# A change to a kernel

A Trainium2 kernel in raw Bass. Each change is traced through the code before it is run; then its result is given, and at the end why.

## The inputs

From the reference program:

~~~python
D_MODEL = 1024
BATCH = 1
SEQ = 256
DEPTH = 1
CHUNK = 64
N_HEADS_A = 4
HEAD_DIM_A = 64
WIDTH_A = N_HEADS_A * 2 * HEAD_DIM_A
Q_BLOCK = 128
N_HEADS_B = 8
HEAD_DIM_B = 64
WIDTH_B = N_HEADS_B * HEAD_DIM_B
N_PREV_CHUNKS = 8
REL_CLIP = 128
IN_COLS = 3 * WIDTH_A + 3 * WIDTH_B + 2 * D_MODEL
N_EXPERTS = 32
TOP_K = 4
D_FF = 1024
SWIGLU_ALPHA = 1.702
SWIGLU_LIMIT = 7.0
EXPERT_BLOCK = 128
DEEPNORM_ALPHA = (2 * DEPTH) ** 0.25
DEEPNORM_BETA = (8 * DEPTH) ** -0.25
LN_EPS = 1e-5
DEPTH_2 = 2
CONV_DIM = D_MODEL // 2
CONV_WIDTH = 3
HG_HEADS = 4
HG_DK = 128
HG_DV = (D_MODEL // 2) // HG_HEADS
HG_FDIM = HG_HEADS * HG_DK
HG_WIDTH = HG_HEADS * HG_DV
SB_HEADS = 16
SB_HEAD_DIM = D_MODEL // SB_HEADS
SB_WIDTH = SB_HEADS * SB_HEAD_DIM
D_FF_2 = 4 * D_MODEL
N_EVEN = (DEPTH_2 + 1) // 2
N_ODD = DEPTH_2 // 2
AB_IN = 3 * CONV_DIM + 2 * HG_FDIM + 2 * HG_WIDTH
AB_MIX = CONV_DIM + HG_WIDTH
EPS = 1e-6
_drawn_inputs = setup_inputs
def setup_inputs(seed=0):
    out = dict(first_inputs(seed))
    for name, value in second_inputs(seed + 1).items():
        if name != "x":
            out[name + "_2"] = value
    return out
def setup_inputs(seed=0):
    import zlib
    import numpy as np
    out = dict(_drawn_inputs(seed))
    spreads = {}
    factors = {'b_gate': 8.0,
     'lambda_q1': 24.707,
     'lambda_k1': 3.845,
     'lambda_q2': 4.682,
     'lambda_k2': 6.963,
     'subln_w': 5.234,
     'rel_bias': 8.0,
     'w_branch_b': 2.9,
     'b_router': 8.0,
     'b_exp_in': 8.0,
     'b_exp_out': 8.0,
     'norm_mix_2': 4.687,
     'norm_mlp_2': 23.16,
     'hg_norm_2': 64.0,
     'lb_logits_2': 7.597,
     'q_norm_2': 200.0,
     'k_norm_2': 200.0,
     'w_qkv_2': 8.0,
     'w_out_c_2': 8.0}
    for name, (base, spread) in spreads.items():
        noise = np.random.default_rng([zlib.crc32(name.encode()), seed]).standard_normal(out[name].shape)
        drawn = base * np.exp(spread * noise) if base else spread * noise
        out[name] = __import__('jax').numpy.asarray(drawn.astype(out[name].dtype))
    for name, factor in factors.items():
        out[name] = (out[name] * factor).astype(out[name].dtype)
    return out
~~~

## The kernel

This version passes the check below. Parts that the changes do not touch are left out, as marked.

~~~python
import math
from contextlib import ExitStack
import concourse.bass as bass
import concourse.mybir as mybir
F32 = mybir.dt.float32
F32R = mybir.dt.float32r
I32 = mybir.dt.int32
ALU = mybir.AluOpType
ACT = mybir.ActivationFunctionType
AX = mybir.AxisListType.X
ds = bass.ds
P = 128
D = 1024
# ... lines 14 to 16 left out
COLS = 512
# ... lines 18 to 22 left out
EPS_LN = 1e-5
EPS_RMS = 1e-6
SCALE = 64 ** -0.5
HA, DA = 4, 64
# ... lines 27 to 31 left out
E = 32
# ... lines 33 to 35 left out
class Core:
# ... lines 37 to 43 left out
    def sem(self, name):
        return self.ctx.enter_context(self.nc.semaphore(name))
class Stream:
    def __init__(self, c, name, slots):
        self.slots = slots
        self.arrived = [c.sem(f"{name}arrived{s}") for s in range(len(slots))]
        self.used = c.sem(name + "used")
# ... lines 51 to 56 left out
def make_experts(c):
# ... lines 58 to 71 left out
    halves = c.sb("moe_halves", [P, RING, BIG_CHUNK], ctx=c.moe)
# ... lines 73 to 82 left out
def make(nc, ctx, dram):
    c = Core(nc, ctx, dram)
    c.ident = c.sb("ident", [P, P])
# ... lines 86 to 92 left out
    c.mv = c.sb("mv", [P, TT, 2])
    c.rv = c.sb("rv", [P, TT])
    c.rs = c.sb("rs", [P, TT])
    c.spill = c.sb("spill", [1, PASSES * E + 1], I32)
    c.psum = ctx.enter_context(nc.psum_tensor("banks", [P, 8, COLS], F32))
    c.bank = [c.psum[:, b, :] for b in range(8)]
    c.arrived = [c.sem(f"arrived{s}") for s in range(RING)]
    c.high_ready = c.sem("high_ready")
    c.low_ready = c.sem("low_ready")
    c.used = c.sem("used")
    c.rv_ready = c.sem("rv_ready")
    c.rs_ready = c.sem("rs_ready")
# ... lines 105 to 121 left out
def load_chunk(c, sp, n, slot, src, whole=False):
    if not isinstance(n, int) or n >= RING:
        sp.wait_ge(c.used if whole else c.low_ready, n - RING + 1)
    sp.dma_start(c.raw[:, slot], src).then_inc(c.arrived[slot], 16)
def split_high(c, act, n, lap, slot):
    act.wait_ge(c.arrived[slot], lap * 16)
    if not isinstance(n, int) or n >= RING:
        act.wait_ge(c.used, n - RING + 1)
    act.activation(c.wh[:, slot], c.raw[:, slot], ACT.Copy).then_inc(c.high_ready, 1)
# ... lines 131 to 134 left out
def multiply_last(c, pe, n, slot, k0, banks, xh=None, xl=None, long=False):
    xh, xl = xh or c.xth, xl or c.xtl
    pe.wait_ge(c.low_ready, n + 1)
    for m in range(len(banks)):
        toks = slice(m * P, m * P + P)
        for k in range(CK):
            for j, (x, w) in enumerate(((xh, c.wh), (xh, c.wl), (xl, c.wh))):
                mm = pe.matmul(banks[m][:, :], x[:, k0 + k, toks], w[:, slot, k], start=False,
                               stop=k == CK - 1 and j == 2, skip_group_check=long)
        if m < len(banks) - 1:
            mm.then_inc(c.tile_used, 1)
    mm.then_inc(c.used, 1)
def multiply_rows(c, pe, n, slot, k0, banks, first, last, xh=None, xl=None, long=False, turn=None):
    xh, xl = xh or c.xth, xl or c.xtl
    pe.wait_ge(c.low_ready, n + 1)
    for k in range(CK):
        if turn is not None and k % 2 == 0:
            pe.wait_ge(c.xl_ready, turn + (k0 + k) // 2 + 1)
        for m in range(len(banks)):
            toks = slice(m * P, m * P + P)
            for j, (x, w) in enumerate(((xh, c.wh), (xh, c.wl), (xl, c.wh))):
                mm = pe.matmul(banks[m][:, :], x[:, k0 + k, toks], w[:, slot, k],
                               start=first and k == 0 and j == 0, stop=last and k == CK - 1 and j == 2,
                               skip_group_check=long)
    mm.then_inc(c.used, 1)
def multiply_tile(c, pe, n, slot, k0, bank, m, first, done):
    pe.wait_ge(c.low_ready, n + 1)
    toks = slice(m * P, m * P + P)
    for k in range(CK):
        for j, (x, w) in enumerate(((c.xth, c.wh), (c.xth, c.wl), (c.xtl, c.wh))):
            mm = pe.matmul(bank[:, :], x[:, k0 + k, toks], w[:, slot, k], start=first and k == 0 and j == 0,
                           stop=k == CK - 1 and j == 2, skip_group_check=True)
    mm.then_inc(done, 1)
def multiply_cols(c, pe, n, slot, k0, banks, first, last, xh=None, xl=None, turn=None):
    xh, xl = xh or c.xth, xl or c.xtl
    pe.wait_ge(c.low_ready, n + 1)
    for k in range(CK):
        if turn is not None and k % 2 == 0:
            pe.wait_ge(c.xl_ready, turn + (k0 + k) // 2 + 1)
        for b in range(COLS // P):
            out = banks[b // 2][:, (b % 2) * S:(b % 2) * S + S]
            cols = slice(b * P, b * P + P)
            for j, (w, x) in enumerate(((c.wh, xh), (c.wh, xl), (c.wl, xh))):
                mm = pe.matmul(out, w[:, slot, k, cols], x[:, k0 + k, :],
                               start=first and k == 0 and j == 0 and b % 2 == 0,
                               stop=last and k == CK - 1 and j == 2, skip_group_check=True)
    mm.then_inc(c.used, 1)
def linked(c, dve, ins):
    c.chain += 1
    ins.then_inc(c.vec_step, 1)
    dve.wait_ge(c.vec_step, c.chain)
def root_act(c, act, v):
    act.wait_ge(c.rv_ready, v + 1)
    act.activation(c.rs[:, :], c.rv[:, :], ACT.Sqrt).then_inc(c.rs_ready, 1)
def layer_norm_dve(c, dve, v, x, gain, shift):
# ... lines 190 to 197 left out
    dve.reciprocal(c.rv[:, :], c.rv[:, :]).then_inc(c.rv_ready, 1)
    for m in range(TT):
        last = dve.scalar_tensor_tensor(x[:, m], x[:, m], c.mv[:, m, 0:1], gain, ALU.subtract, ALU.mult)
    linked(c, dve, last)
    dve.wait_ge(c.rs_ready, v + 1)
    for m in range(TT):
        last = dve.scalar_tensor_tensor(x[:, m], x[:, m], c.rs[:, m:m + 1], shift, ALU.mult, ALU.add)
# ... lines 205 to 219 left out
def turn_act(c, act, v, banks, kt=KT, at=0):
    for b in range(kt // 2):
        act.wait_ge(c.turned, v + b + 1)
        act.activation(c.xth[:, at + 2 * b:at + 2 * b + 2, :], banks[b][:, :].rearrange("p (k s) -> p k s", k=2),
                       ACT.Copy).then_inc(c.xh_ready, 1)
# ... lines 225 to 227 left out
        part = slice(at + 2 * b, at + 2 * b + 2)
# ... lines 229 to 236 left out
        self.layer, self.first, self.count, self.bank = layer, first, count, bank
        self.chunks = PANEL * count
        self.W = c.chunk
# ... lines 240 to 243 left out
        self.rows = rows
# ... lines 245 to 249 left out
def ada_source(c, layer, j):
    return rows_cols(c.dram["ada_w_2"][layer], j % 2 * 512, j // 2 * COLS)
GROUP = 32
def mod_chunk(c, pe, part, j):
# ... lines 254 to 256 left out
    pe.wait_ge(c.arrived[n % RING], (n // RING + 1) * 16)
    mod_product(c, pe, part, j, c.raw[:, n % RING]).then_inc(c.used, 1)
def mod_product(c, pe, part, j, rows):
    p, h = j // PANEL, j % PANEL
    for k in range(CK):
        mm = pe.matmul(c.bank[part.bank][k * GROUP:k * GROUP + GROUP, :],
                       c.silu[:, h * CK + k, PANELS - 1 - p:PANELS - 1 - p + GROUP],
                       rows[:, k], start=j == 0,
                       stop=j == part.chunks - 1, skip_group_check=True)
    return mm
# ... lines 267 to 273 left out
def mod_passed(c, eng, split_ready, part):
    eng.wait_ge(c.used, part.W + part.chunks - part.early)
    eng.sem_inc(split_ready, part.chunks - part.early)
# ... lines 277 to 280 left out
def mod_bias_dve(c, dve, part):
    dve.wait_ge(c.folded, part.number)
    dve.wait_ge(part.loaded, 16)
    dve.tensor_tensor(part.rows, c.bank[part.bank][0:part.count, :], part.rows, ALU.add).then_inc(part.done, 1)
# ... lines 285 to 297 left out
def mod_store_act(c, act, part):
    act.wait_ge(part.done, 1)
    row = part.layer * PANELS + part.first
    act.dma_start(c.mod_rows[row:row + part.count, :], part.rows).then_inc(c.mod_stored, 16)
# ... lines 302 to 306 left out
def phase_in(c):
    nc, d = c.nc, c.dram
    W = c.chunk
    panels = 10
    after = panels * 2
# ... lines 312 to 340 left out
    with ExitStack() as local, nc.Block() as block:
# ... lines 342 to 349 left out
        def _(sp):
# ... lines 351 to 359 left out
            for n in range(LOADED):
                if n == 1:
                    sp.wait_ge(norm_loaded, 32)
                if n == 2:
                    sp.wait_ge(c.rs_ready, 1)
# ... lines 365 to 380 left out
        def _(pool):
            pool.memset(c.ident[:, :], 0.0).then_inc(ident_step, 1)
# ... lines 383 to 418 left out
            pool.sem_inc(c.bias_ready, 1)
# ... lines 420 to 422 left out
            pool.sem_inc(c.bias_ready, 1)
# ... lines 424 to 449 left out
        def _(dve):
# ... lines 451 to 459 left out
            dve.reciprocal(c.rv[:, :], c.rv[:, :]).then_inc(c.rv_ready, 1)
            dve.wait_ge(norm_loaded, 32)
            for m in range(TT):
                linked(c, dve, dve.scalar_tensor_tensor(c.x[:, m], c.x[:, m], c.mv[:, m, 0:1], gain[:, :],
                                                        ALU.subtract, ALU.mult))
                if m == 0:
                    dve.wait_ge(c.rs_ready, 1)
# ... lines 467 to 508 left out
            dve.sem_inc(gates_ready, 1)
# ... lines 510 to 531 left out
def phase_attend(c):
# ... lines 533 to 549 left out
    with ExitStack() as local:
# ... lines 551 to 559 left out
        ss = c.sb("ss", [P, TT, HA], ctx=local)
        part = c.first_part = ModPart(c, 0, 0, FIRST_MOD, 7, c.va[0:FIRST_MOD, 0, :], a[:, 0].rearrange("p j s -> p (j s)"), "mod0a_")
        W, after = part.W, part.chunks
# ... lines 563 to 573 left out
        def _(pe):
            def scores(u):
# ... lines 576 to 579 left out
                for j in range(2):
                    half = slice(j * 64, j * 64 + 64)
                    out = c.bank[2 * (u % 2) + j][:, 0:S]
                    mm = pe.matmul(out, qk[half, 0, h, m * P:m * P + P], qk[half, 1, h, :],
                                   start=True, stop=True)
                mm.then_inc(scored, 1)
# ... lines 586 to 594 left out
            def mix(u):
# ... lines 596 to 599 left out
                for j in range(1 if u < diff else 2):
                    for k in range(TT):
                        wt = at[:, u % 2, (2 * j + k) * P:(2 * j + k) * P + P]
                        if u < diff:
                            mm = pe.matmul(c.bank[6][:, 0:P], wt, c.va[:, k, h * P:h * P + P],
                                           start=k == 0, stop=k == 1)
                        else:
                            v0 = (2 * h + j) * 64
                            mm = pe.matmul(c.bank[6][:, j * 64:j * 64 + 64], wt, c.vb[:, k, v0:v0 + 64],
                                           start=k == 0, stop=k == 1)
                mm.then_inc(mixed, 1)
# ... lines 611 to 632 left out
        def _(act):
# ... lines 634 to 636 left out
            def exps(u):
                act.wait_ge(maxed, u + 1)
                for j in range(2):
                    x = act.activation(e[:, u % 2, j], s[:, u % 2, j], ACT.Exp, bias=nmax[:, u % 2, j:j + 1],
                                       accum_out=total[:, u % 2, j:j + 1])
                x.then_inc(exped, 1)
            def key(u):
# ... lines 644 to 647 left out
                act.activation(at[:, u % 2, 0:w], c.bank[4 + u % 2][:, 0:w], ACT.Copy).then_inc(keyed, 1)
            for u in range(units + 1):
                if u < units:
                    exps(u)
                if u == units - 1:
                    act.sem_inc(c.high_ready, part.chunks)
                    split_high(c, act, W + after, (W + after) // RING + 1, after % RING)
                if u == units:
                    act.wait_ge(sub_rv, 1)
                    act.activation(ss[:, :, :], ss[:, :, :], ACT.Sqrt).then_inc(sub_rs, 1)
# ... lines 658 to 665 left out
        def _(dve):
            dve.wait_ge(c.bias_ready, 1)
            def bias(u):
# ... lines 669 to 700 left out
            def norm_a(step):
# ... lines 702 to 705 left out
                elif step == 2:
                    linked(c, dve, dve.tensor_scalar(ss[:, :, :], ss[:, :, :], 1.0 / 128, EPS_LN, ALU.mult, ALU.add))
                    dve.reciprocal(ss[:, :, :], ss[:, :, :]).then_inc(sub_rv, 1)
# ... lines 709 to 712 left out
            for u in range(units + 2):
# ... lines 714 to 717 left out
                if u == units + 1:
                    dve.sem_inc(c.low_ready, part.chunks)
# ... lines 720 to 742 left out
def phase_merge(c):
    nc, d = c.nc, c.dram
    W = c.chunk
    after = 8
    rest = PANELS - FIRST_MOD
    w_out = d["w_out"][0]
    st, it = c.moe_ring, c.items
# ... lines 750 to 766 left out
    with ExitStack() as local:
# ... lines 768 to 776 left out
        before = c.sb("before", [P, P], ctx=local)
# ... lines 778 to 788 left out
        part = ModPart(c, 0, FIRST_MOD, rest, 3, gb[0:rest, 0, :], gb[:, 1, :], "mod0b_")
        V = part.W + part.chunks
        @block.sync
        def _(sp):
            def expert(n):
                layer, e, which = first_chunks()[n]
                w = d["w_exp_in" if layer == 1 else "w_exp_out"][0, e]
                sp.dma_start(st.slots[n], (first_rows if layer == 1 else second_rows)(w, which)
                             ).then_inc(st.arrived[n], 16)
# ... lines 798 to 834 left out
        def _(act):
# ... lines 836 to 846 left out
            act.activation(wrh[:, :, :], wr[:, :, :], ACT.Copy).then_inc(router_split, 1)
# ... lines 848 to 860 left out
            act.activation(lt[:, :], c.bank[0][0:E, 0:S], ACT.Copy).then_inc(logits_kept, 1)
# ... lines 862 to 866 left out
        def _(dve):
# ... lines 868 to 882 left out
            for m in range(TT):
                linked(c, dve, gated(mg[:, m, 0:COLS], m, c.bank[m][:, :], slice(0, COLS)))
                dve.tensor_tensor(mg[:, m, 0:COLS], mg[:, m, 0:COLS], mg[:, m, COLS:D], ALU.add).then_inc(merged, 1)
            dve.wait_ge(merged, 2)
            for m in range(TT):
# ... lines 888 to 893 left out
                dve.tensor_tensor(mg[:, m, COLS:D], mg[:, m, COLS:D], gb[:, m, :], ALU.add).then_inc(merged, 1)
# ... lines 895 to 906 left out
            def stats(m):
                linked(c, dve, dve.bn_aggr(c.mv[:, m, :], c.stats[:, m].rearrange("p a b -> p (a b)")))
                linked(c, dve, dve.tensor_scalar(c.rv[:, m:m + 1], c.mv[:, m, 1:2], EPS_LN, None, ALU.add))
                dve.reciprocal(c.rv[:, m:m + 1], c.rv[:, m:m + 1]).then_inc(c.rv_ready, 1)
# ... lines 911 to 918 left out
            dve.wait_ge(c.rs_ready, 2)
# ... lines 920 to 926 left out
            dve.wait_ge(c.rs_ready, 3)
# ... lines 928 to 985 left out
        def _(pe):
# ... lines 987 to 1021 left out
            for k in range(KT):
                for j, (w, x) in enumerate(((wrh, c.xth), (wrl, c.xth), (wrh, c.xtl))):
                    mm = pe.matmul(c.bank[0][0:E, 0:S], w[:, k, :], x[:, k, :],
                                   start=k == 0 and j == 0, stop=k == KT - 1 and j == 2)
            mm.then_inc(logits_done, 1)
            pe.wait_ge(logits_kept, 1)
            for m in range(TT):
                mm = pe.transpose(c.bank[0][:, S + m * E:S + m * E + E], lt[:, m * P:m * P + P], c.ident[0:E, 0:E])
            mm.then_inc(logits_done, 1)
# ... lines 1031 to 1040 left out
ITEM = 6
FIRST = 4
SECONDS = 2
FRONT = 2
HALF = 64
FF = 1024
def first_rows(w, k):
    return w[ds(k * 2 * P, 2 * P), :].rearrange("(p r) n -> p (r n)", r=2)
def second_rows(w, j):
# ... lines 1050 to 1052 left out
        def sem(signal):
            return c.sem("item_" + signal)
# ... lines 1055 to 1083 left out
def gather_pe(c, pe, it, n, par, count):
    pe.wait_ge(it.chosen, n + 1)
    wide = count * CAP
    for g in range(2):
        bank = c.bank[hid_banks(c, par) + g]
        for k in range(CK):
            kk = g * CK + k
            rows = slice(kk // 2 * 2 * P + kk % 2, kk // 2 * 2 * P + kk % 2 + 2 * P - 1, 2)
            for m in range(TT):
                mm = pe.matmul(bank[:, k * wide:k * wide + wide], c.x[:, m, rows],
                               c.choice[:, m, 0:count, :].rearrange("p a s -> p (a s)"),
                               start=m == 0, stop=m == TT - 1)
        mm.then_inc(it.gathered, 1)
# ... lines 1097 to 1110 left out
def turn_back_pe(c, pe, it, seq, par):
    pe.wait_ge(it.weighed, seq + 1)
    for m in range(TT):
        t = pe.transpose(c.bank[hid_banks(c, par) + 1][:, m * P:m * P + P], c.weighed[:, m, :], c.ident[:, :])
# ... lines 1115 to 1119 left out
def first_layer_pe(c, st, pe, k, slot, laps, par, own):
    pe.wait_ge(st.arrived[slot], laps)
    for r in range(2):
        for pn in range(2):
            for half in range(2):
                at = r * 2 * FF + half * FF + pn * COLS
                mm = pe.matmul(c.bank[hid_banks(c, par) + pn][half * HALF:half * HALF + HALF, :],
# ... lines 1127 to 1135 stand in the diff
                           st.slots[slot][:, at:at + COLS], start=j == 0 and r == 0, stop=j == SECONDS - 1 and r == 3,
                           skip_group_check=True)
    mm.then_inc(st.used, 1)
def turn_hidden_pe(c, pe, it, seq, par):
    pe.wait_ge(it.gate_kept, seq + 1)
    pe.wait_ge(it.up_kept, seq + 1)
    for q in range(KT):
        pn, at = q // CK, q % CK
# ... lines 1144 to 1153 stand in the diff
                           start=False, stop=False, skip_group_check=True)
    mm.then_inc(it.combined, 1)
def keep_gate_act(c, st, act, it, seq, par, used):
    act.wait_ge(st.used, used)
# ... lines 1158 to 1163 left out
def sigmoid_act(c, act, it, seq):
    act.wait_ge(it.glu_ready, seq + 1)
    act.activation(c.sig[:, :, :], c.gate_half[:, :, :], ACT.Sigmoid, scale=1.702).then_inc(it.sig_ready, 1)
# ... lines 1167 to 1170 left out
def swiglu_dve(c, st, dve, it, seq, par, expert, free):
# ... lines 1172 to 1178 left out
    turned = c.psum[:, b0:b0 + 2, :].rearrange("p b (j x) -> p (b j) x", j=CK)
    def bias(at):
        return c.bias_in[:, ds(expert * 16 + at, 8)].unsqueeze(2).to_broadcast([P, 8, CAP])
    dve.wait_ge(it.turned, seq + 2)
    step(dve.tensor_tensor(c.gate_half[:, :, :], turned[:, :, 0:CAP], bias(0), ALU.add))
    dve.tensor_scalar(c.gate_half[:, :, :], c.gate_half[:, :, :], 7.0, None, ALU.min).then_inc(it.glu_ready, 1)
    step(dve.tensor_tensor(c.up_half[:, :, :], turned[:, :, CAP:SLOTS], bias(8), ALU.add))
# ... lines 1186 to 1190 left out
    dve.wait_ge(st.used, free)
# ... lines 1192 to 1194 left out
EXPERT_SLOTS = 10
BIG_CHUNK = 2 * CK * COLS
CYCLE = 10
# ... lines 1198 to 1204 left out
def first_chunks():
    turn = [(layer, 2 - layer, which) for layer, which in order_of(True)]
    return ([(1, 0, k) for k in range(FIRST)] + turn)[:EXPERT_SLOTS]
def phase_experts(c):
    nc, d = c.nc, c.dram
    W = c.chunk
    w1, w2 = d["w_exp_in"][0], d["w_exp_out"][0]
    st, it = c.moe_ring, c.items
# ... lines 1213 to 1223 left out
    c.ln2 = c.sb("ln2", [P, 2, D], ctx=c.exp)
    c.ln2_loaded = c.sem("ln2_loaded")
    def laps(lap, u, j):
        return lap * (16 * CYCLE * ITEM // EXPERT_SLOTS) + 16 * ((u * ITEM + FIRST + j) // EXPERT_SLOTS + 1)
    def slot(u, j):
        return (u * ITEM + FIRST + j) % EXPERT_SLOTS
    def used(seq, j):
        return seq * ITEM + (FIRST + j + 1)
    def turns(eng, body):
        with eng.Fori(0, E // CYCLE) as i:
            for u in range(CYCLE):
                body(i * CYCLE + u, i, u, True, True)
    ahead, last = E - 2, E - 1
    first_of_last = used(ahead, FIRST - 1)
    second_of_ahead = used(ahead, FIRST + SECONDS - 1)
    second_of_last = used(last, SECONDS - 1)
    def pair(lap, u):
# ... lines 1241 to 1246 stand in the diff
        bias_out = [t[0:E, :, :].rearrange("p a s -> p (a s)") for t in (c.gate_half, c.up_half)]
        weight_t = c.sb("weight_t", [E, S], ctx=local)
        @block.sync
        def _(sp):
            load_spill(sp, "sp")
            def turn(seq, lap, u, more, later):
                for j, (layer, which) in enumerate(order_of(more, later)):
                    if isinstance(seq, int) and used(seq, j) <= EXPERT_SLOTS:
                        continue
# ... lines 1256 to 1263 stand in the diff
                for u in range(CYCLE):
                    turn(i * CYCLE + u, i, u, True, True)
            for u in range(E % CYCLE):
# ... lines 1267 to 1269 left out
        def _(act):
# ... lines 1271 to 1274 left out
            for j, name in enumerate(("ln2_g", "ln2_b")):
                act.dma_start(c.ln2[:, j, :], d[name][0].partition_broadcast(P)).then_inc(c.ln2_loaded, 16)
            act.wait_ge(weight_turned, 1)
            act.copy(weight_t[:, :], c.bank[6][0:E, 0:S]).then_inc(weight_kept, 1)
            def turn(seq, lap, u, more, later):
                par = u % 2
                keep_gate_act(c, st, act, it, seq, par, seq * ITEM + FIRST)
                if par and more:
                    keep_low_act(c, act, it, pair(lap, u + 1), 1 - par, 2)
                sigmoid_act(c, act, it, seq)
                keep_back_act(c, act, it, seq, par)
                keep_y_act(c, st, act, it, seq, par, used(seq, FRONT + SECONDS - 1))
            turns(act, turn)
            keep_gate_act(c, st, act, it, ahead, 0, ahead * ITEM + FIRST)
# ... lines 1289 to 1296 left out
        def _(dve):
# ... lines 1298 to 1301 left out
            def turn(seq, lap, u, more, later):
# ... lines 1303 to 1310 left out
                if not par and later:
                    dve.wait_ge(it.gathered, pair(lap, u) * 2 + 2)
# ... lines 1313 to 1321 left out
        def _(pe):
            for started in (it.turned, it.combined):
                pe.sem_inc(started, 1)
# ... lines 1325 to 1342 left out
            def turn(seq, lap, u, more, later):
                par = u % 2
                if par and more:
                    gather_pe(c, pe, it, pair(lap, u + 1), 1 - par, 2)
                turn_hidden_pe(c, pe, it, seq, par)
                if par and more:
                    rows_ready(pe, it, pair(lap, u + 1))
                for j, (layer, which) in enumerate(order_of(more)):
                    if layer == 1:
                        if which == FIRST - 1:
                            combine_pe(c, pe, it, seq, par)
                        first_layer_pe(c, st, pe, which, slot(u, j), laps(lap, u, j), 1 - par, 1 - par)
                    else:
                        if which == 0:
                            pe.wait_ge(it.hidden, seq + 1)
                            turn_back_pe(c, pe, it, seq, par)
                        second_layer_pe(c, st, pe, which, slot(u, j), laps(lap, u, j), par)
            turns(pe, turn)
            lap = E // CYCLE
            turn_hidden_pe(c, pe, it, ahead, 0)
            for k in range(FIRST):
# ... lines 1364 to 1366 left out
                first_layer_pe(c, st, pe, k, slot(0, k), laps(lap, 0, k), 1, 1)
            for j in range(SECONDS):
                second_layer_pe(c, st, pe, j, slot(0, FIRST + j), laps(lap, 0, FIRST + j), 0)
                if j == 0:
                    turn_hidden_pe(c, pe, it, last, 1)
            pe.wait_ge(it.hidden, last + 1)
            turn_back_pe(c, pe, it, last, 1)
# ... lines 1374 to 1381 stand in the diff
    w1, w2 = d["w_exp_in"][0], d["w_exp_out"][0]
    st = Stream(c, "spill_", c.moe_ring.slots[0:SPILL_SLOTS])
    it = c.items
    def items(eng, name, body):
        count = eng.alloc_register("spill_seq_" + name)
        eng.reg_mov(count, E)
        with eng.If(c.any_spill[name]):
            with eng.Fori(1, PASSES) as b:
                with eng.Fori(0, E) as e:
                    flag = eng.value_load(c.spill[0:1, ds(b * E + e, 1)], min_val=0, max_val=1)
                    with eng.If(flag):
                        seq = eng.snap(count, min_val=E, max_val=E + S * TOPK // CAP - 1)
                        body(seq, b * E + e, e)
# ... lines 1395 to 1405 stand in the diff
    def gathers(seq):
        return seq + (E // 2 - E)
    def used(seq, n):
        return seq * ITEM + (SPILL_SLOTS + n - E * ITEM)
    def spill_sp(sp):
        def body(seq, item, e):
            for j in range(ITEM):
                w = (w1 if j < FIRST else w2)[ds(e, 1)].rearrange("a r c -> (a r) c")
                sp.wait_ge(st.used, used(seq, j + 1 - SPILL_SLOTS))
                sp.dma_start(st.slots[j % SPILL_SLOTS], first_rows(w, j) if j < FIRST else second_rows(w, j - FIRST)
                             ).then_inc(st.arrived[j % SPILL_SLOTS], 16)
        items(sp, "sp", body)
    def spill_act(act):
        def body(seq, item, e):
# ... lines 1420 to 1423 left out
            keep_y_act(c, st, act, it, seq, 0, used(seq, ITEM))
# ... lines 1425 to 1435 left out
    def spill_pe(pe):
        pe.sem_inc(st.used, SPILL_SLOTS)
# ... lines 1438 to 1454 left out
def high(c, act, n):
    split_high(c, act, n, n // RING + 1, n % RING)
def gain_dve(c, dve, layer, j):
    dve.wait_ge(c.norm_loaded, 64)
    dve.wait_ge(c.mod_kept, layer + 1 if j == 0 else 2 * layer + 1)
    linked(c, dve, dve.scalar_tensor_tensor(c.gain_cols[:, :], mod_cols(c, layer, 3 * j + 1), 1.0,
                                            c.norm_cols[:, layer, j, :], ALU.add, ALU.mult))
def mod_cols(c, layer, vector):
    return c.mod_cols[:, layer, vector * KT:vector * KT + KT]
def modulate_act(c, act, v, banks, layer, j, parts=range(KT // 2)):
    shift = mod_cols(c, layer, 3 * j)
    for b in parts:
        act.wait_ge(c.turned, v + b + 1)
        for k in (2 * b, 2 * b + 1):
            h = act.activation(c.ht[:, k, :], banks[b][:, k % 2 * S:k % 2 * S + S], ACT.Identity,
                               bias=shift[:, k:k + 1], scale=c.gain_cols[:, k:k + 1])
# ... lines 1471 to 1473 left out
        part = slice(2 * b, 2 * b + 2)
# ... lines 1475 to 1481 left out
def make_second(c):
# ... lines 1483 to 1486 left out
    c.ss = c.sb("ss2", [P, TT], ctx=c.two)
    c.half_ss = c.sb("half_ss", [P, 2, TT], ctx=c.two)
    c.first_ss = c.sb("first_ss", [P, TT], ctx=c.two)
    c.x_ready = c.sem("x_ready")
# ... lines 1491 to 1494 left out
def norm_stats_dve(c, dve, v, m, halves):
    for h in range(2):
        st = dve.bn_stats(c.stats[:, m, h, :], halves[h])
    linked(c, dve, st)
    linked(c, dve, dve.bn_aggr(c.mv[:, m, :], c.stats[:, m].rearrange("p a b -> p (a b)")))
    linked(c, dve, dve.tensor_scalar(c.rv[:, m:m + 1], c.mv[:, m, 1:2], EPS_LN, None, ALU.add))
    dve.reciprocal(c.rv[:, m:m + 1], c.rv[:, m:m + 1]).then_inc(c.rv_ready, 1)
def norm_apply_dve(c, dve, v, m, source, gain, shift):
    linked(c, dve, dve.scalar_tensor_tensor(c.x[:, m].rearrange("p (h n) -> p h n", h=2), source, c.mv[:, m, 0:1],
                                            gain.rearrange("p (h n) -> p h n", h=2), ALU.subtract, ALU.mult))
    dve.wait_ge(c.rs_ready, v + 1)
    dve.scalar_tensor_tensor(c.x[:, m], c.x[:, m], c.rs[:, m:m + 1], shift, ALU.mult, ALU.add).then_inc(c.x_ready, 1)
def root_tile_act(c, act, v, m):
    act.wait_ge(c.rv_ready, v + 1)
    act.activation(c.rs[:, m:m + 1], c.rv[:, m:m + 1], ACT.Sqrt).then_inc(c.rs_ready, 1)
def square_tile_act(c, act, m, junk, ready):
    act.wait_ge(c.x_ready, ready)
    act.activation(junk[:, m], c.x[:, m], ACT.Square, accum_out=c.ss[:, m:m + 1]).then_inc(c.squared, 1)
def rms_tile_dve(c, dve, m, squared):
    dve.wait_ge(c.squared, squared)
    linked(c, dve, dve.tensor_scalar(c.ss[:, m:m + 1], c.ss[:, m:m + 1], 1.0 / D, EPS_RMS, ALU.mult, ALU.add))
    dve.reciprocal(c.rv[:, m:m + 1], c.ss[:, m:m + 1]).then_inc(c.rv_ready, 1)
def diag_tile_dve(c, dve, v, m):
    dve.wait_ge(c.rs_ready, v + 1)
    dve.tensor_scalar(c.diag[:, m, :], c.ident[:, :], c.rs[:, m:m + 1], None, ALU.mult).then_inc(c.h_ready, 1)
# ... lines 1520 to 1529 left out
BEFORE = 4
# ... lines 1531 to 1583 left out
def halves(t, w):
# ... lines 1585 to 1626 left out
def scale_dve(c, dve, l):
# ... lines 1628 to 1631 left out
    dve.tensor_tensor(halves(c.qq[l % 2][:, :, :], w)[:, :, 1], halves(c.q[:, :, :], w)[:, :, 1],
                      halves(c.dd[l % 2], w)[:, :, 1], ALU.mult)
    dve.tensor_tensor(halves(c.kk[l % 2][:, :, :], w)[:, :, 0], halves(c.key[:, :, :], w)[:, :, 0],
                      halves(c.dd[l % 2], w)[:, :, 0], ALU.mult).then_inc(c.scaled, 1)
def phase_project_ab(c):
    nc, d = c.nc, c.dram
    W = c.chunk
    ring = c.moe_ring
# ... lines 1640 to 1642 left out
        return c.bank[at:at + 2]
    spill_sp, spill_act, spill_dve, spill_pe = spill_bodies(c)
    c.moe_summed = c.sem("moe_summed")
    lns = 3
# ... lines 1647 to 1652 stand in the diff
    sigmoid_ready = c.sem("hg_sigmoid")
# ... lines 1654 to 1660 stand in the diff
    c.ya = c.sb("ya", [P, 4, S], ctx=cm)
    c.q = c.sb("q", [P, HG, S], ctx=cm)
    c.f = c.sb("f", [P, HG, S], ctx=cm)
    c.v = c.sb("v", [P, TT, D2], ctx=cm)
# ... lines 1665 to 1672 left out
    part = c.scan_part = ModPart(c, 1, 0, SCAN_MOD, 7, mod_rows[:, :], c.kk[1][:, 0:2].rearrange("p h s -> p (h s)"),
                                 "mod1a_")
    part.early = BEFORE
    part.W = c.chunk + 2 * panels
    junk = c.ht[:, :, :].rearrange("p (m k) s -> p m (k s)", m=TT)
    def free(place):
        return E * ITEM - (E * ITEM - 1 - place) % EXPERT_SLOTS
    block = c.block
# ... lines 1681 to 1691 stand in the diff
            gate_load(c, sp, 0)
            load_static(c, sp, RING, 2 * panels + RING)
        @block.gpsimd
        def _(pool):
            pool.wait_ge(c.moe_summed, 2)
# ... lines 1697 to 1717 left out
                pool.memset(t[:, :, :], 0.0).then_inc(c.zeroed, 1)
            pool.wait_ge(conv_done, 1)
            for t in c.qq:
                pool.memset(t[:, :, :], 0.0).then_inc(c.zeroed, 1)
# ... lines 1722 to 1734 stand in the diff
            with nc.allow_non_contiguous_dma(reason="3072 numbers, once"):
                act.dma_start(c.conv[:, :, :], d["conv_w_2"][0].rearrange("w (k p) -> p w k", p=P)
                              ).then_inc(conv_loaded, 16)
                act.dma_start(c.lb_in[:, :, :], d["lb_logits_2"].rearrange("r (k p) -> p r k", p=P)
                              ).then_inc(conv_loaded, 16)
            for n in range(AHEAD, 10):
                high(c, act, W + n)
            act.wait_ge(c.lb_step, 1)
            act.activation(c.lb[:, :, :], c.lb[:, :, :], ACT.Exp).then_inc(c.lb_exp, 1)
            for n in range(10, 2 * panels):
                high(c, act, W + n)
# ... lines 1746 to 1749 left out
            for h in range(HG):
                act.activation(c.key[:, h], c.f[:, h], ACT.Identity, bias=c.lb2[:, 1, h:h + 1],
                               scale=c.lb2[:, 2, h:h + 1])
            for h in range(HG):
                x = act.activation(c.f[:, h], c.f[:, h], ACT.Ln, bias=c.lb2[:, 0, h:h + 1], scale=c.lb2[:, 1, h:h + 1])
            x.then_inc(c.forget, 1)
            act.wait_ge(c.used, W + 12)
            act.activation(c.hg[:, :, :], c.psum[:, 0:2, :], ACT.Sigmoid).then_inc(sigmoid_ready, 1)
            for l in (1, 2):
                decay_act(c, act, l)
# ... lines 1760 to 1773 stand in the diff
            low(c, dve, W)
            halve_dve(c, dve, 16, (0, 1))
            low(c, dve, W + 1)
            halve_dve(c, dve, 16, (2, 3))
            for p in range(panels):
                for n in range(2 * p + 2, min(2 * p + 4, 2 * panels)):
# ... lines 1780 to 1799 left out
                for b in range(2):
# ... lines 1801 to 1805 left out
                    elif p == 2:
                        last = dve.tensor_tensor(c.ac[:, tiles, :], wide, c.ac[:, tiles, :], ALU.mult)
                    elif kinds[p] == "T":
                        last = dve.tensor_copy(outs[p][:, tiles, :], wide)
                    elif p == 6:
# ... lines 1811 to 1814 left out
                if p == 2:
# ... lines 1816 to 1822 left out
                            last = dve.scalar_tensor_tensor(c.ya[:, k, back:S], c.ac[:, k, 0:S - back],
                                                            c.conv[:, 2 - back, k:k + 1], c.ya[:, k, back:S],
                                                            ALU.mult, ALU.add)
                        linked(c, dve, last)
# ... lines 1827 to 1836 stand in the diff
                    pe.wait_ge(evacuated, p - 1)
                for h in range(2):
                    n = W + 2 * p + h
                    if p == 0:
# ... lines 1841 to 1844 left out
def phase_recur(c):
    nc, d = c.nc, c.dram
    W = c.chunk + PANEL * SCAN_MOD - BEFORE
# ... lines 1848 to 1857 left out
    with ExitStack() as local:
# ... lines 1859 to 1861 left out
        part = c.scan_part
# ... lines 1863 to 1865 left out
        def _(sp):
            load_static(c, sp, RING, part.chunks - BEFORE + 4 + LOADED)
# ... lines 1868 to 1874 left out
        def _(act):
# ... lines 1876 to 1880 left out
            act.activation(c.xth[:, 0:4, :], c.ya[:, :, :], ACT.Copy).then_inc(ya_split, 1)
# ... lines 1882 to 1884 left out
            act.activation(kk0[:, :, :].rearrange("p h s -> p (h s)").rearrange("p (m n) -> p m n", m=TT),
                           c.psum[:, 4:6, :], ACT.Square).then_inc(out_step, 1)
# ... lines 1887 to 1896 left out
        def _(dve):
# ... lines 1898 to 1930 left out
            dve.reciprocal(sq[:, :, :], sq[:, :, :]).then_inc(out_step, 1)
# ... lines 1932 to 1951 left out
        def _(pe):
            def pairs(l):
# ... lines 1954 to 1958 left out
                for m in range(TT if l < levels - 1 else 1):
                    for h in range(HG):
                        m2 = m if l < levels - 1 else 1
                        mm = pe.matmul(c.bank[2 * (l % 2) + m][:, h * P:h * P + P], k[:, h, m * P:m * P + P],
                                       q[:, h, m2 * P:m2 * P + P], start=True, stop=True)
                mm.then_inc(c.paired, 1)
            def sums(l):
                pe.wait_ge(masked, l + 1)
                for m in range(TT if l < levels - 1 else 1):
                    for h in range(HG):
                        m2 = m if l < levels - 1 else 1
                        mm = pe.matmul(c.bank[4 + m2][:, h * P:h * P + P],
# ... lines 1971 to 1973 left out
                mm.then_inc(summed, 1)
# ... lines 1975 to 1992 left out
def add_first_dve(c, dve, used, banks, gate):
# ... lines 1994 to 1996 left out
        last = dve.tensor_tensor(c.x[:, m, 0:COLS], c.x[:, m, 0:COLS], c.h[:, m, 0:COLS], ALU.add)
    last.then_inc(c.x_ready, 1)
def gate_tile_dve(c, dve, m, banks, gate):
    linked(c, dve, dve.tensor_tensor(c.h[:, m, COLS:D], banks[m], gate[:, COLS:D], ALU.mult))
def add_tile_dve(c, dve, m):
    dve.tensor_tensor(c.x[:, m, COLS:D], c.x[:, m, COLS:D], c.h[:, m, COLS:D], ALU.add).then_inc(c.x_ready, 1)
# ... lines 2003 to 2006 left out
def factor_dve(c, dve, site, m):
# ... lines 2008 to 2010 left out
    dve.reciprocal(c.rv[:, m:m + 1], c.rv[:, m:m + 1]).then_inc(c.rv_ready, 1)
# ... lines 2012 to 2025 left out
def squares_act(c, act, site, junk):
    v, seen = FIRST_RMS + TT + TT * site, SEEN + SEEN_EACH * site
    act.wait_ge(c.x_ready, seen + 1)
# ... lines 2029 to 2031 left out
    for m in range(TT):
        act.wait_ge(c.x_ready, seen + 2 + m)
# ... lines 2034 to 2043 left out
def phase_mlp(c, layer):
    nc, d = c.nc, c.dram
    W = c.chunk
# ... lines 2047 to 2051 left out
    with ExitStack() as local:
# ... lines 2053 to 2073 left out
        def _(act):
            modulate_act(c, act, turn, c.bank[4:8], layer, 1)
            act.sem_inc(c.relu_ready, 2) if layer == 0 else None
            def quarter(i, more):
# ... lines 2078 to 2081 left out
                for p in range(2):
# ... lines 2083 to 2088 left out
                    act.activation(ah[:, CK * p:CK * p + CK, :], relu[:, p], ACT.Square).then_inc(c.act_high, 1)
# ... lines 2090 to 2097 left out
        def _(dve):
            halve_dve(c, dve, turn)
            dve.sem_inc(c.act_ready, 2) if layer == 0 else None
# ... lines 2101 to 2160 left out
SB = 16
SD = D // SB
def phase_qkv(c):
    nc, d = c.nc, c.dram
    W = c.chunk
# ... lines 2166 to 2181 left out
    with ExitStack() as local:
# ... lines 2183 to 2185 left out
        ss = c.sb("head_ss", [P, TT * SB], ctx=local)
# ... lines 2187 to 2192 left out
        def _(pool):
            pool.wait_ge(c.x_ready, SEEN + 2 * SEEN_EACH)
# ... lines 2195 to 2202 left out
        def _(act):
# ... lines 2204 to 2206 left out
            for p in range(panels):
                for n in range(2 * p + 2, min(2 * p + 4, 2 * panels)):
                    high(c, act, W + n)
                if p in (1, 3):
# ... lines 2211 to 2215 left out
                    act.activation(ss[:, :], ss[:, :], ACT.Sqrt).then_inc(head_rs, 1)
                if p in (3, 5):
                    t = p // 2 - 1
                    for b in range(4):
                        act.wait_ge(qk_turned, 4 * t + b + 1)
                        act.activation((c.qt, c.kt)[t][:, 2 * b:2 * b + 2, :],
                                       c.bank[4 + b].rearrange("p (k s) -> p k s", k=2), ACT.Copy).then_inc(qk_kept, 1)
        @block.vector
        def _(dve):
            halve_dve(c, dve, 26)
            for p in range(panels):
# ... lines 2227 to 2234 left out
                dve.tensor_copy(out[:, :, cols], c.psum[:, p % 2 * 2:p % 2 * 2 + 2, :]).then_inc(evacuated, 1)
                if p in (1, 3):
# ... lines 2237 to 2241 left out
                    dve.reciprocal(ss[:, :], ss[:, :]).then_inc(head_rv, 1)
# ... lines 2243 to 2270 left out
def phase_stick(c):
    nc, d = c.nc, c.dram
    W = c.chunk + PANEL * STICK_MOD
# ... lines 2274 to 2285 left out
    with ExitStack() as local:
# ... lines 2287 to 2292 left out
        part = ModPart(c, 1, SCAN_MOD, STICK_MOD, 7, mod_rows[:, :], rest[:, 0].rearrange("p j s -> p (j s)"), "mod1b_")
# ... lines 2294 to 2304 left out
        def _(pe):
            def scores(u):
# ... lines 2307 to 2309 left out
                for j in range(2):
                    half = slice(j * 64, j * 64 + 64)
                    mm = pe.matmul(c.bank[2 * m + j][:, 0:w], c.qt[half, u // 2, m * P:m * P + P],
                                   c.kt[half, u // 2, 0:w], start=True, stop=True)
                mm.then_inc(scored, 1)
# ... lines 2315 to 2323 left out
            def mix(u):
# ... lines 2325 to 2327 left out
                for j in range(2):
                    for k in range(u % 2 + 1):
                        v0 = (u // 2 * 2 + j) * SD
                        mm = pe.matmul(c.bank[6][:, j * SD:j * SD + SD],
                                       at[:, u % 2, (2 * j + k) * P:(2 * j + k) * P + P], c.v16[:, k, v0:v0 + SD],
                                       start=k == 0, stop=k == u % 2)
                mm.then_inc(mixed, 1)
# ... lines 2335 to 2363 left out
        def _(act):
            mod_bias_load(c, act, part)
            def split(u):
# ... lines 2367 to 2373 left out
                act.activation(rest[:, u % 2, :, 0:width(u)], z, ACT.Sigmoid, scale=-1.0).then_inc(broken, 1)
# ... lines 2375 to 2445 left out
def phase_store(c, out):
    stored = c.sem("stored")
    @c.block.sync
    def _(sp):
        seen = SEEN + 3 * SEEN_EACH
        sp.wait_ge(c.x_ready, seen + 1)
        for m in range(TT):
            sp.dma_start(out[0, m * P:m * P + P, 0:COLS], c.x[:, m, 0:COLS]).then_inc(stored, 16)
        for m in range(TT):
            sp.wait_ge(c.x_ready, seen + 2 + m)
            sp.dma_start(out[0, m * P:m * P + P, COLS:D], c.x[:, m, COLS:D]).then_inc(stored, 16)
# ... lines 2457 to 2502 left out
~~~

## The check

Each version is built for the chip and then run in the instruction-level simulator with its race detector on. The run must end, and the outputs must be finite and agree with the reference within bounds. A version can fail by a data race, a semaphore race, a deadlock, NaN or inf, wrong values, a read of memory that it has not written, or a refusal by the build. The simulator fills memory that was never written with NaN and refuses most reads of bytes that still belong to an earlier tile. The race detector takes semaphore waits and drains, with what follows from them, as order. Queue order serves between TensorE's matmuls and transposes, except in the row-tile case below; on another engine it does not order a compute instruction's write after an earlier compute instruction's read, whatever the distance. It also counts as data races, when nothing orders them, two engines on one PSUM bank and 32-partition quadrant, reads included; two matmuls from different row tiles of one tiling mode into one bank and quadrant; and two Pool instructions in which different Q7 cores both read or both write the same 16 partitions, the cores being counted from each operand's start partition. A wait on an engine's compute instruction covers its earlier compute instructions. Most reads of SBUF or PSUM bytes last written under another tensor's name are refused, padding included.

## Change 1, to the kernel above

~~~diff
--- before.py
+++ after.py
@@ -1127,9 +1127,11 @@
                                c.xs[:, 2 * k + r, own * CAP:own * CAP + CAP], st.slots[slot][:, at:at + COLS], start=k == 0 and r == 0,
                                stop=k == FIRST - 1 and r == 1, skip_group_check=True)
     mm.then_inc(st.used, 1)
-def second_layer_pe(c, st, pe, j, slot, laps, par):
+def second_layer_pe(c, st, pe, j, slot, laps, par, halves=None):
     pe.wait_ge(st.arrived[slot], laps)
     for r in range(4):
+        if halves is not None and r == 2:
+            pe.wait_ge(halves, 16 * (E * ITEM // EXPERT_SLOTS + 1))
         for half in range(2):
             at = r * D + half * COLS
             mm = pe.matmul(c.bank[hid_banks(c, par)][half * HALF:half * HALF + HALF, :], c.acts[:, 4 * j + r, :],
@@ -1144,10 +1146,12 @@
         t = pe.transpose(c.bank[hid_banks(c, par) + pn][:, q % CK * P:q % CK * P + P],
                          c.hid[:, pn, at::CK], c.ident[:, :])
     t.then_inc(it.turned, 1)
-def combine_pe(c, pe, it, seq, par):
+def combine_pe(c, pe, it, seq, par, tile_done=None):
     pe.wait_ge(it.y_kept, seq + 1)
     pe.wait_ge(it.back_kept, seq + 1)
     for m in range(TT):
+        if m and tile_done is not None:
+            mm.then_inc(tile_done, 1)
         for half in range(2):
             rows = slice(half * HALF, half * HALF + HALF)
             mm = pe.matmul(c.bank[2 * m + half], c.back[rows, m * P:m * P + P], c.y[rows, :],
@@ -1241,6 +1245,8 @@
         return lap * (CYCLE // 2) + u // 2
     block = c.block
     c.any_spill = {}
+    c.tile_summed = c.sem("tile_summed")
+    c.last_half = st.arrived[(E * ITEM) % EXPERT_SLOTS]
     def load_spill(eng, name):
         c.any_spill[name] = eng.value_load(c.spill[0:1, PASSES * E:PASSES * E + 1], min_val=0, max_val=1)
     with ExitStack() as local:
@@ -1256,8 +1262,15 @@
                     sp.wait_ge(st.used, used(seq, j) - EXPERT_SLOTS)
                     e = seq + 1 if layer == 1 else seq
                     w = (w1 if layer == 1 else w2)[ds(e, 1)].rearrange("a r c -> (a r) c")
-                    sp.dma_start(st.slots[slot(u, j)], (first_rows if layer == 1 else second_rows)(w, which)
-                                 ).then_inc(st.arrived[slot(u, j)], 16)
+                    rows = (first_rows if layer == 1 else second_rows)(w, which)
+                    if isinstance(seq, int) and seq == last and j == SECONDS - 1:
+                        sp.dma_start(st.slots[slot(u, j)][:, 0:2 * D], rows[:, 0:2 * D]
+                                     ).then_inc(st.arrived[slot(u, j)], 16)
+                        sp.wait_ge(st.used, E * ITEM - EXPERT_SLOTS + 1)
+                        sp.dma_start(st.slots[slot(u, j)][:, 2 * D:4 * D], rows[:, 2 * D:4 * D]
+                                     ).then_inc(c.last_half, 16)
+                    else:
+                        sp.dma_start(st.slots[slot(u, j)], rows).then_inc(st.arrived[slot(u, j)], 16)
             for u in range(CYCLE):
                 turn(u, 0, u, True, True)
             with sp.Fori(1, E // CYCLE) as i:
@@ -1374,8 +1387,8 @@
             for j in range(SECONDS):
                 if j == SECONDS - 1:
                     combine_pe(c, pe, it, ahead, 0)
-                second_layer_pe(c, st, pe, j, slot(1, j), laps(lap, 1, j), 1)
-            combine_pe(c, pe, it, last, 1)
+                second_layer_pe(c, st, pe, j, slot(1, j), laps(lap, 1, j), 1, c.last_half if j == SECONDS - 1 else None)
+            combine_pe(c, pe, it, last, 1, c.tile_summed)
 SPILL_SLOTS = 3
 def spill_bodies(c):
     d = c.dram
@@ -1395,11 +1408,13 @@
                         eng.reg_add(count, count, 1)
                     eng.nop()
             if name == "pe":
-                eng.transpose(c.bank[7][:, 0:P], c.ident[:, :], c.ident[:, :]).then_inc(c.moe_summed, 1)
+                eng.transpose(c.bank[5][:, 0:P], c.ident[:, :], c.ident[:, :]).then_inc(c.moe_summed, 1)
             else:
                 eng.wait_ge(c.moe_summed, 1)
             eng.nop()
-        if name != "pe":
+        if name == "dve":
+            eng.wait_ge(c.tile_summed, 1)
+        elif name != "pe":
             eng.wait_ge(it.combined, E + 1)
     def laps(seq, j):
         return seq * (16 * ITEM // SPILL_SLOTS) + 16 * (j // SPILL_SLOTS + 1 - E * ITEM // SPILL_SLOTS)
@@ -1647,6 +1662,7 @@
     panels = 7
     kinds = "TTTTTNN"
     evacuated = c.sem("ab_evacuated")
+    stat_step = c.sem("stat_step")
     conv_loaded = c.sem("conv_loaded")
     mask_step = c.mask_step = c.sem("mask_step")
     c.masks = 1 + 3 * 7
@@ -1654,7 +1670,7 @@
     cm = c.hgrn
     with ExitStack() as early:
         gap = c.sb("gap", [P, BEFORE, CK, COLS], ctx=early)
-    gap_loaded = [c.sem(f"gap_loaded{j}") for j in range(BEFORE // 2)]
+    gap_loaded = ring.arrived[EXPERT_SLOTS - 5:EXPERT_SLOTS - 5 + BEFORE // 2]
     c.h = c.sb("h", [P, TT, D], ctx=cm)
     c.ab = c.sb("ab", [P, 4, S], ctx=cm)
     c.ac = c.sb("ac", [P, 4, S], ctx=cm)
@@ -1681,11 +1697,14 @@
     if True:
         @block.sync
         def _(sp):
+            for n in range(BEFORE):
+                if n % 2 == 0:
+                    sp.wait_ge(ring.used, free(EXPERT_SLOTS - 5 + n // 2))
+                sp.dma_start(gap[:, n], ada_source(c, 1, n)).then_inc(gap_loaded[n // 2], 16)
             for n in range(RING):
                 if n % 2 == 0:
                     sp.wait_ge(ring.used, free(EXPERT_SLOTS - 1 - RING // 2 + n // 2))
                 load_chunk(c, sp, W + n, (W + n) % RING, static_source(c, W + n))
-                sp.dma_start(gap[:, n], ada_source(c, 1, n)).then_inc(gap_loaded[n // 2], 16)
             spill_sp(sp)
             sp.wait_ge(c.moe_summed, 2)
             sp.wait_ge(c.mod_stored, 32)
@@ -1722,13 +1741,20 @@
         @block.scalar
         def _(act):
             spill_act(act)
-            high(c, act, W)
+            act.activation(junk[:, 1], c.psum[:, 2:4, :].rearrange("p h n -> p (h n)"), ACT.Identity, accum_out=c.ss[:, 1:2]
+                           ).then_inc(stat_step, 1)
+            act.wait_ge(stat_step, 1)
+            act.activation(c.mv[:, 1, 0:1], c.ss[:, 1:2], ACT.Copy, scale=-1.0 / D).then_inc(stat_step, 1)
             root_tile_act(c, act, lns, 0)
+            act.wait_ge(stat_step, 2)
+            act.activation(junk[:, 1], c.psum[:, 2:4, :].rearrange("p h n -> p (h n)"), ACT.Square, bias=c.mv[:, 1, 0:1],
+                           accum_out=c.mv[:, 1, 1:2]).then_inc(stat_step, 1)
             square_tile_act(c, act, 0, junk, 1)
             root_tile_act(c, act, lns + 1, 1)
             root_tile_act(c, act, FIRST_RMS, 0)
             square_tile_act(c, act, 1, junk, 2)
             root_tile_act(c, act, FIRST_RMS + 1, 1)
+            high(c, act, W)
             modulate_act(c, act, 16, turn_banks, 0, 0, (0, 1))
             high(c, act, W + 1)
             modulate_act(c, act, 16, turn_banks, 0, 0, (2, 3))
@@ -1760,14 +1786,21 @@
         @block.vector
         def _(dve):
             spill_dve(dve)
+            norm_stats_dve(c, dve, lns, 0, c.bank[0:2])
+            dve.wait_ge(c.ln2_loaded, 32)
+            norm_apply_dve(c, dve, lns, 0, c.psum[:, 0:2, :], c.ln2[:, 0, :], c.ln2[:, 1, :])
+            dve.wait_ge(stat_step, 3)
+            linked(c, dve, dve.tensor_scalar(c.rv[:, 1:2], c.mv[:, 1, 1:2], 1.0 / D, EPS_LN, ALU.mult, ALU.add))
+            dve.reciprocal(c.rv[:, 1:2], c.rv[:, 1:2]).then_inc(c.rv_ready, 1)
+            linked(c, dve, dve.scalar_tensor_tensor(c.x[:, 1].rearrange("p (h n) -> p h n", h=2), c.psum[:, 2:4, :],
+                                                    c.mv[:, 1, 0:1], c.ln2[:, 0, :].rearrange("p (h n) -> p h n", h=2),
+                                                    ALU.add, ALU.mult))
+            rms_tile_dve(c, dve, 0, 1)
+            gain_dve(c, dve, 0, 0)
             dve.sem_inc(c.moe_summed, 2)
-            gain_dve(c, dve, 0, 0)
-            dve.wait_ge(c.ln2_loaded, 32)
-            norm_stats_dve(c, dve, lns, 0, c.bank[0:2])
-            norm_apply_dve(c, dve, lns, 0, c.psum[:, 0:2, :], c.ln2[:, 0, :], c.ln2[:, 1, :])
-            norm_stats_dve(c, dve, lns + 1, 1, c.bank[2:4])
-            rms_tile_dve(c, dve, 0, 1)
-            norm_apply_dve(c, dve, lns + 1, 1, c.psum[:, 2:4, :], c.ln2[:, 0, :], c.ln2[:, 1, :])
+            dve.wait_ge(c.rs_ready, lns + 2)
+            dve.scalar_tensor_tensor(c.x[:, 1], c.x[:, 1], c.rs[:, 1:2], c.ln2[:, 1, :], ALU.mult, ALU.add
+                                     ).then_inc(c.x_ready, 1)
             diag_tile_dve(c, dve, FIRST_RMS, 0)
             rms_tile_dve(c, dve, 1, 2)
             diag_tile_dve(c, dve, FIRST_RMS + 1, 1)
@@ -1827,10 +1860,10 @@
                     dve.tensor_tensor(c.ya[:, :, :], c.ya[:, :, :], c.ab[:, :, :], ALU.mult).then_inc(conv_done, 1)
         @block.tensor
         def _(pe):
+            for j in range(BEFORE):
+                pe.wait_ge(gap_loaded[j // 2], 16 * (E * ITEM // EXPERT_SLOTS + 2))
+                mod_product(c, pe, part, j, gap[:, j])
             spill_pe(pe)
-            for j in range(BEFORE):
-                pe.wait_ge(gap_loaded[j // 2], 32)
-                mod_product(c, pe, part, j, gap[:, j])
             scale_turn_tiles_pe(c, pe, 0, turn_banks)
             for p in range(panels):
                 if p >= 2:
~~~

### Trace

1. The diff, in order.
- `second_layer_pe`: optional wait on `halves` before r=2.
- `combine_pe`: optional increment on m=0's last matmul.
- `phase_experts`: `tile_summed`; `last_half` aliases a ring semaphore; the last chunk is loaded in two DMAs.
- PE tail passes both new arguments.
- `spill_bodies`: the dummy transpose moves from bank 7 to bank 5; the vector queue waits on `tile_summed` instead of `combined`.
- `phase_project_ab`: `stat_step`; `gap_loaded` becomes ring semaphores 5 and 6; gap loads go first.
- Scalar queue: tile 1 statistics from banks 2 and 3; `high(W)` moves later.
- Vector queue: reordered; the `moe_summed` increment moves later.
- PE: gap products run before `spill_pe`.

2. Split load, counts. `E * ITEM` is 192, so chunk places are 0..191 and slot is place mod 10. The last chunk has `used(31, 1)` = 31*6+4+1+1 = 192, hence place 191, slot (6+4+1)%10 = 1. Slot 1 sees places 1, 11, ..., 191: 20 arrivals, 320. PE's wait is `laps(3, 1, 1)` = 3*96 + 16*(11//10+1) = 288+32 = 320. That counts the first half's DMA.

3. Can the alias confuse an earlier wait? `last_half` is `arrived[192 % 10]` = slot 2, with places 2..182: 19 arrivals, 304. The half adds 16 for 320; PE waits 16*(19+1) = 320. Before issuing, sync waits `used` >= 192-10+1 = 183, so place 182 is consumed and PE's wait at 304 is over. The increment is therefore ordered after that wait.

4. Bytes. r=0,1 read columns 0:2D and r=2,3 read 2D:4D, matching the two DMAs; a slot holds BIG_CHUNK = 4096 = 4*D. The slot's previous occupant, place 181, is covered by `used(seq, j) - EXPERT_SLOTS` = 182, which both halves follow. The tail call that makes `seq` an integer is left out; the existing `isinstance(seq, int)` test shows integers are passed in unrolled turns. If it were not one, the whole chunk would load in one DMA and `c.last_half` would never get its last 16; the `E % CYCLE` Python loop makes an integer natural.

5. `tile_done`. At m=1's start `mm` is m=0, half 1, the last write to banks 0 and 1. The two halves are separate row tiles, but the Trainium skill states matmuls complete in program order, so the increment covers both. The vector queue then reads banks 0 and 1 while PE writes banks 2 and 3: different banks. It also writes `c.x[:, 0]`; the gathers that read `c.x` precede on PE and are covered.

6. Do the scalar and vector queues meet in a bank? Scalar reads `c.psum[:, 2:4]` after `combined` >= E+1 = 33: one starting increment plus 32 combines, so m=1 is complete. Vector touches banks 2 and 3 only after `dve.wait_ge(stat_step, 3)`, put on the Square that is scalar's last read there. No bank overlap remains. PE's next writes besides bank 7 need `h_ready`, or the products after the turn, later in the vector stream.

7. Statistics, hazards on one queue. Identity writes `junk[:, 1]` and `c.ss[:, 1:2]`, stat_step 1, waited. Copy reads `ss` and writes `mv[:, 1, 0:1]`, stat_step 2, waited before Square takes it as bias and rewrites `junk[:, 1]`. Later `square_tile_act(1)` overwrites `ss[:, 1:2]` after the wait for 2, and `junk[:, 1]` after `x_ready` 2, which follows vector's wait for 3. Every reuse has a wait.

8. Values. mv0 = -sum/D; mv1 = sum((x+mv0)^2). Vector forms mv1/D + EPS_LN, its reciprocal, then scalar's root; (x + mv0)*gain, then times rs plus shift. That is the same layer norm. Operands: PSUM input on scalar and one PSUM tensor input on vector, both legal; outputs are SBUF.

9. Does the interleaving close a cycle? With lns=3:
- vector rv 4 -> scalar root, rs 4 -> vector x_ready 1.
- scalar Square, behind that root in its queue, needs besides it only its own stat_step 2, giving 3 -> vector rv 5.
- scalar square 0 on x_ready 1 -> squared 1 -> vector rv 6.
- scalar roots at rv 5 and 6 (taking FIRST_RMS as lns+2; the line is left out) -> rs 5, 6.
- vector rs 5 -> x_ready 2 -> squared 2 -> rv 7 -> rs 7.

No loop. Rewrites: `rv[:, 0]` follows squared 1, after scalar's first root; `rs[:, 0]` follows x_ready 1; `rs[:, 1]` follows x_ready 2.

10. Later `moe_summed`. `gain_dve` now runs before the +2. Could its `norm_loaded` or `mod_kept` come from work gated by `moe_summed` >= 2? Sync's gated code is printed: mod_stored, `gate_load`, `load_static`. Pool's body is partly left out. `mod_kept` counts ones, so no DMA signals it; PE, scalar and vector show no such producer before this point in the phase, which points to an earlier phase. This is not fully closed by a printed line. With a spill, PE adds 1 and vector 2, so >= 2 still needs vector; the MoE sums are complete through stat_step 3.

11. Gap semaphores. Slot 5: places 5..185, 19 arrivals, 304; two gap DMAs make 336. Slot 6 likewise, 186 last. PE waits 16*(19+2) = 336. Sync waits `free(5)` = 192 - 186%10 = 186 and `free(6)` = 187, after places 185 and 186 are consumed, so the old waits on these semaphores are over.

12. Gap bytes. gap is 32 KiB, two slots of 16 KiB; the new waits fit slots 5 and 6, beside the raw chunks' `free(7)` and `free(8)` (RING is 4). The old waits were 188 and 189, so safety rests on gap really lying only on slots whose last places the new waits cover; its placement is left out. The buffer is wholly written before reading. Could scalar's early `junk[:, 1]` write overlap gap? The old code already left junk writes unordered against PE's gap reads and passed, and junk lies in a tensor live at the same time.

13. Bank 7. PE's gap products go there after `combine_pe(last)`, which waits `y_kept` and `back_kept`, so scalar's reads of hidden banks 6 and 7 are over. The four outputs are four 32-partition column groups. A spill would run with par 0, and its dummy transpose now targets bank 5, leaving bank 7's partial sum alone. Parts of the spill PE body are left out.

14. Moved `high(W)`: it waits for a chunk sync loads before `spill_sp`; vector's `low(W)` follows the diag work, which needs only earlier roots. No cycle. Semaphore count: two added, two removed.

15. Weighing. The printed counts agree: 320, 320, 336, 183, 186, 187. The riskiest new access is vector's read of banks 2 and 3 beside scalar's, closed by `dve.wait_ge(stat_step, 3)`. Residual risk: gap's address under the earlier waits (a data race), then a hidden producer for `gain_dve` (a deadlock). The forecast is a pass.

Verdict before the run: it passes the check (chance of passing: 82 in 100).

### Result

The version passed the check. It also gave the right result on a Trainium2 chip.

## Why change 1 passed

A near version failed with a semaphore race:

~~~text
SemaphoreRace: PE (I-5194) waits for semaphore $122 moe_arrived2 >= 304, which can be met by SP (I-3148) (incremented it to 304) and also by SP (I-3173) (incremented it to 320): on hardware the wait may pass after either.
~~~

From that version to this one:

~~~diff
--- before.py
+++ after.py
@@ -1267,4 +1267,5 @@
                         sp.dma_start(st.slots[slot(u, j)][:, 0:2 * D], rows[:, 0:2 * D]
                                      ).then_inc(st.arrived[slot(u, j)], 16)
+                        sp.wait_ge(st.used, E * ITEM - EXPERT_SLOTS + 1)
                         sp.dma_start(st.slots[slot(u, j)][:, 2 * D:4 * D], rows[:, 2 * D:4 * D]
                                      ).then_inc(c.last_half, 16)
@@ -1796,4 +1797,6 @@
                                                     ALU.add, ALU.mult))
             rms_tile_dve(c, dve, 0, 1)
+            gain_dve(c, dve, 0, 0)
+            dve.sem_inc(c.moe_summed, 2)
             dve.wait_ge(c.rs_ready, lns + 2)
             dve.scalar_tensor_tensor(c.x[:, 1], c.x[:, 1], c.rs[:, 1:2], c.ln2[:, 1, :], ALU.mult, ALU.add
@@ -1802,6 +1805,4 @@
             rms_tile_dve(c, dve, 1, 2)
             diag_tile_dve(c, dve, FIRST_RMS + 1, 1)
-            dve.sem_inc(c.moe_summed, 2)
-            gain_dve(c, dve, 0, 0)
             low(c, dve, W)
             halve_dve(c, dve, 16, (0, 1))
~~~

The easiest break is the borrowed semaphore. `c.last_half = st.arrived[(E * ITEM) % EXPERT_SLOTS]` is slot 2's arrival semaphore (192 % 10 = 2). That slot's own chunks, places 2 to 182, arrive 19 times and bring it to 304, and PE waits for that 304 before it consumes place 182. The second half of the last chunk adds 16 more, to 320.

What keeps it right is `sp.wait_ge(st.used, E * ITEM - EXPERT_SLOTS + 1)`, a wait for 183. PE increments `st.used` on the last matmul of each chunk, so 183 means place 182 is consumed and the wait at 304 is past before the half is issued.

Without that line the sync queue has waited only for `used` 182, which covers place 181. Both DMAs could then bring `moe_arrived2` past 304 while PE still waits there. The near version's message says so: the wait `moe_arrived2 >= 304` "can be met by SP (I-3148)" to 304 "and also by SP (I-3173)" to 320. The rule comes from the message; the skill's DMA page warns likewise that two DMAs in flight on one semaphore can satisfy a wait before the earlier one's data has fully landed.

The trace in hindsight. Step 3 decided it: slot 2, 19 arrivals, 304, and the wait for 183 that puts the half's increment after PE's wait. Steps 4, 9, 10, 12 and 13 rested partly on left-out lines: the tail call, the value of FIRST_RMS, the producer of `mod_kept`, the address of `gap`, and the spill body. The pass settles for the simulator that `gain_dve` before the `moe_summed` increment does not deadlock and that the gap loads do not race. The chip run gave the right result too. Whether that run or the check took the spill path is not shown.

To carry over. When a DMA borrows a ring slot's arrival semaphore, check that its issue waits until the consumer has passed its last wait for that slot's own chunks, or until the increments that this wait counts have all arrived, by counting that slot's own arrivals, not those of the slot being filled.
